# A change to a kernel

A Trainium2 kernel in Tile. Each change is traced through the code before it is run; then its result is given, and at the end why.

## The inputs

From the reference program:

~~~python
D_MODEL = 2048
BATCH = 1
SEQ = 256
DEPTH = 1
D_CONV = D_MODEL // 2
CONV_GROUPS = 16
CONV_WIDTH = 3
D_ATTN = D_MODEL - D_CONV
N_HEADS = 8
HEAD_DIM = D_ATTN // N_HEADS
D_MIX = D_CONV + D_ATTN
D_IN = 4 * D_CONV + 4 * D_ATTN
MOBA_BLOCK = 256
MOBA_TOPK = 3
Q_CHUNK = 64
EPS = 1e-6
CTX_LEN = 256
GRID_W = 64
HEAD_DIM_2 = 64
N_Q_HEADS = D_MODEL // (2 * HEAD_DIM_2)
N_KV_HEADS = N_Q_HEADS // 4
ATTN_WIDTH = N_Q_HEADS * HEAD_DIM_2
KV_WIDTH = N_KV_HEADS * HEAD_DIM_2
POOL_WINDOWS = (2, 4, 8, 16)
POOL_GROUPS = len(POOL_WINDOWS)
POOL_WIDTH = D_MODEL - ATTN_WIDTH
POOL_GROUP_DIM = POOL_WIDTH // POOL_GROUPS
MIX_WIDTH = ATTN_WIDTH + POOL_WIDTH
IN_WIDTH = ATTN_WIDTH + 2 * KV_WIDTH + POOL_WIDTH
D_FF = 4 * D_MODEL
WINDOW = 128
BLOCK = 128
ROPE_BASE = 10000.0
N_MOD = 6
NEG_INF = -1e30
_drawn_inputs = setup_inputs
def setup_inputs(seed=0):
    out = dict(first_inputs(seed))
    for name, value in second_inputs(seed + 1).items():
        if name != "x":
            out[name + "_2"] = value
    return out
def setup_inputs(seed=0):
    import zlib
    import numpy as np
    out = dict(_drawn_inputs(seed))
    spreads = {}
    factors = {'ctx_2': 4.045,
     'norm_attn_w_2': 8.0,
     'norm_mlp_w_2': 7.36,
     'attn_sink_2': 8.0,
     'pool_scale_2': 3.065,
     'final_norm_w_2': 2.915}
    for name, (base, spread) in spreads.items():
        noise = np.random.default_rng([zlib.crc32(name.encode()), seed]).standard_normal(out[name].shape)
        drawn = base * np.exp(spread * noise) if base else spread * noise
        out[name] = __import__('jax').numpy.asarray(drawn.astype(out[name].dtype))
    for name, factor in factors.items():
        out[name] = (out[name] * factor).astype(out[name].dtype)
    return out
~~~

## The kernel

This version passes the check below. Parts that the changes do not touch are left out, as marked.

~~~python
from contextlib import ExitStack
import numpy as np
import concourse.bass as bass
import concourse.tile as tile
from concourse import mybir
from concourse._compat import with_exitstack
F32 = mybir.dt.float32
F32R = mybir.dt.float32r
AF = mybir.ActivationFunctionType
OP = mybir.AluOpType
AX = mybir.AxisListType
PSUM = bass.MemoryType.PSUM
P = 128
S = 256
D = 2048
KT = D // P
DFF = 4 * D
EPS = 1e-6
NEG = -1e30
C_ID, C_TRI, C_ANTI = 0, 128, 256
# ... lines 21 to 32 left out
):
    nc = tc.nc
    mm = nc.tensor.matmul
    x, w_in, w_out = x[0], w_in[0], w_out[0]
# ... lines 37 to 47 stand in the diff
    masks = cp.tile([P, 3 * P], F32R, name="masks")
    ident_r, tri_r, anti_r = masks[:, 0:P], masks[:, P:2 * P], masks[:, 2 * P:]
    ones = cp.tile([P, P], F32, name="ones")
# ... lines 51 to 93 stand in the diff
        nc.vector.tensor_scalar(v, ss, 1.0 / n, EPS, op0=OP.mult, op1=OP.add)
        nc.scalar.activation(s, v, AF.Sqrt)
        nc.vector.reciprocal(s, s)
        t = pool.tile([P, width], F32, tag=tag + "t", name="rt")
        nc.vector.tensor_tensor(t, s, s, op=OP.mult)
        nc.vector.scalar_tensor_tensor(t, t, -0.5, v, op0=OP.mult, op1=OP.mult)
        nc.vector.scalar_tensor_tensor(dst, t, 1.5, s, op0=OP.add, op1=OP.mult)
    def nat_rstd(xt):
# ... lines 102 to 110 stand in the diff
        rstd(r, s2, D, 2, sp, "n")
        return r
    def row_bcast(dst, r):
        ps = aux("rb")
        for t in range(2):
            rb = st.tile([P, 512], F32, tag="junk", name="rbc", bufs=1)[:, 0:P]
            nc.vector.tensor_scalar(rb, ones, r[:, t:t + 1], None, op0=OP.mult)
            mm(ps[:, t * P:(t + 1) * P], rb, ident, start=True, stop=True)
        nc.scalar.copy(dst, ps[:, 0:S])
# ... lines 120 to 126 stand in the diff
                                           op0=OP.mult, op1=OP.mult)
            if sh is not None:
                nc.scalar.activation(act[:, 0, j], t[:, j], AF.Identity, bias=sh[:, k:k + 1])
# ... lines 130 to 140 stand in the diff
            L = st.tile([P, 2, 512], F32R, tag="wL", name="wL", bufs=3)
            split(H, L, raw[:, 2 * i:2 * i + 2])
            halves.append((H, L))
        return halves
    def t_group(ps, halves, act, first, last):
        for k in range(4):
            H, L = halves[k // 2]
            kk = k % 2
            ah, al = act[:, 0, k], act[:, 1, k]
# ... lines 150 to 157 left out
    def n_group(ps, halves, act, first, last):
        for k in range(4):
            H, L = halves[k // 2]
            kk = k % 2
            for t in range(2):
                ah, al = act[:, 0, k, t * P:(t + 1) * P], act[:, 1, k, t * P:(t + 1) * P]
# ... lines 164 to 215 stand in the diff
            ps = aux("tin")
            for j in range(2):
                for t in range(2):
# ... lines 219 to 248 stand in the diff
        sqa = p1.tile([P, S], F32, name="sqa")
        sqc = p1.tile([P, 2 * S], F32, name="sqc")
        def unit(kind, w, c0, acts, name, rate, rows=None):
            ps = psm.tile([P, 2, 512], F32, tag="main", name=name)
            n = len(acts)
# ... lines 254 to 262 stand in the diff
                for hh in range(4):
                    junk = st.tile([P, 512], F32, tag="junk", name="junk", bufs=1)
                    nc.scalar.activation(junk[:, 0:P], ps[:, t, hh * P:(hh + 1) * P], AF.Square,
                                         accum_out=ss[:, 4 * t + hh:4 * t + hh + 1])
            r = sp.tile([P, 8], F32, tag="qr", name="qr")
            rstd(r, ss, P, 8, sp, "q")
            qn = p1.tile([P, 2, 512], F32, tag="w4", name="qn", bufs=4)
# ... lines 270 to 274 left out
            qT = p1.tile([P, 4, S], F32, tag="w4", name=name, bufs=4)
# ... lines 276 to 285 left out
        def attn1(hd, qT, kT, v, hh):
            sc = aux("sc1")
            q0, q1 = qT[:, hh, 0:P], qT[:, hh, P:S]
            mm(sc[:, 0:P], q0, kT[:, hh, 0:P], start=True, stop=False, skip_group_check=True)
            mm(sc[:, 0:P], ident_r, tri_r, start=False, stop=False, skip_group_check=True)
            mm(sc[:, P:3 * P], q1, kT[:, hh, :], start=False, stop=False, skip_group_check=True)
            mm(sc[:, 2 * P:3 * P], ident_r, tri_r, start=False, stop=True, skip_group_check=True)
            mx = sp.tile([P, 2], F32, tag="mx", name="mx")
            nc.vector.reduce_max(mx[:, 0:1], sc[:, 0:P], axis=AX.X)
            nc.vector.reduce_max(mx[:, 1:2], sc[:, P:3 * P], axis=AX.X)
            nm = sp.tile([P, 2], F32, tag="nm", name="nm")
            nc.vector.tensor_scalar(nm, mx, -SC1, None, op0=OP.mult)
            pr = p1.tile([P, 3 * P], F32, tag="pr", name="pr", bufs=2)
            sm = sp.tile([P, 2], F32, tag="sm", name="sm")
            nc.scalar.activation(pr[:, 0:P], sc[:, 0:P], AF.Exp, bias=nm[:, 0:1], scale=SC1, accum_out=sm[:, 0:1])
            nc.scalar.activation(pr[:, P:3 * P], sc[:, P:3 * P], AF.Exp, bias=nm[:, 1:2], scale=SC1, accum_out=sm[:, 1:2])
# ... lines 302 to 312 stand in the diff
            nc.scalar.copy(yaT[:, hd], o[:, 0:S])
            if hd == 0:
                nc.scalar.activation(sqa, o[:, 0:S], AF.Square)
            else:
                sq = p1.tile([P, S], F32, tag="sqt", name="sqt")
                nc.scalar.activation(sq, o[:, 0:S], AF.Square)
                nc.vector.tensor_tensor(sqa, sqa, sq, op=OP.add)
        def mix_act(act, yT, gain_off, rBn, f0, sz):
            t = st.tile([P, 4, S], F32, tag="hs", name="hs", bufs=1)
            for j in range(4):
                nc.vector.scalar_tensor_tensor(t[:, j], yT[:, f0 + j], vt[:, gain_off + f0 + j:gain_off + f0 + j + 1],
                                               rBn, op0=OP.mult, op1=OP.mult)
            nc.vector.tensor_tensor(t, t, sz, op=OP.mult)
# ... lines 326 to 331 stand in the diff
            ps = unit(n_group, w_in, 6144 + 512 * half, h, "v_ps", RATE1)
            v = p1.tile([P, 2, 512], F32, tag="w4", name="v", bufs=4)
# ... lines 334 to 340 stand in the diff
            hc = p1.tile([P, 4, S], F32, tag="w4", name="hc", bufs=4)
            for i in range(2):
                nc.scalar.copy(hc[:, 2 * i:2 * i + 2], ps[:, i].rearrange("p (j s) -> p j s", j=2))
# ... lines 344 to 355 left out
            for i in range(2):
# ... lines 357 to 359 left out
                if half == 0 and i == 0:
                    nc.scalar.activation(sqc, y, AF.Square)
                else:
# ... lines 363 to 372 stand in the diff
                ps = unit(t_group, w_in, c0 + 512 * half, h, "z_ps", RATE1)
                sz = p1.tile([P, 4, S], F32, tag="w4", name="sz", bufs=4)
                for i in range(2):
                    nc.scalar.activation(sz[:, 2 * i:2 * i + 2], ps[:, i].rearrange("p (j s) -> p j s", j=2), AF.Silu)
# ... lines 377 to 404 stand in the diff
            for j in range(2):
                k = 2 * kp + j
                jj = k % 4
                t = p2.tile([P, S], F32, tag="ct", name="ct")
                nc.vector.scalar_tensor_tensor(t, ps[:, j], A_C[:, k:k + 1], rBx, op0=OP.mult, op1=OP.mult)
                nc.scalar.activation(a[:, 0, jj], t, AF.Identity, bias=SH_C[:, k:k + 1])
# ... lines 411 to 424 stand in the diff
        def pair_T(src, pr):
            ps = aux("pairT")
            for t in range(2):
# ... lines 428 to 430 left out
        LO, HI = slice(0, 64), slice(64, P)
        SIDES = ((LO, HI), (HI, LO))
        def rope(dst, ps, t, nh):
            src = ps.rearrange("p (h d) -> p h d", d=64)
            cos = rope_t[:, 0, t].unsqueeze(1).to_broadcast([P, nh, 64])
            m2 = p3.tile([P, 8, 64], F32, tag="t2", name="m2")
# ... lines 437 to 451 left out
        def kv_evac(ps, off, roped):
            kd = p3.tile([P, 2, 8, 64], F32, tag="w4", name="kd")
# ... lines 454 to 459 left out
            cs = slice(off * S, off * S + S)
            for pr in range(2):
                pk = pair_T(kd, pr)
                for i, (own, other) in enumerate(SIDES):
                    g = 2 * pr + i
                    for side in (own, other):
                        nc.scalar.copy(KH[side, g, cs], pk[own])
                        nc.vector.tensor_tensor(KL[side, g, cs], pk[own], KH[own, g, cs].bitcast(F32),
                                                op=OP.subtract)
        ps = unit(n_group, w_in2, 1024, hc_acts, "ckv", RATE3)
# ... lines 470 to 475 stand in the diff
            for t in range(2):
# ... lines 477 to 526 stand in the diff
                ps = unit(n_group, w_in2, 1536 + 512 * half, h2, "u2", RATE3)
                band = pp.tile([P, 2, 2, BW], F32, tag="band", name="band")
                nc.sync.dma_start(band, cst[:, C_BAND0:C_COS].rearrange("p (a g w) -> p a g w", a=2, g=4)[
                    :, :, 2 * half:2 * half + 2])
                pw = pp.tile([P, 2, 2, S], F32, tag="pw", name="pw")
                for gg in range(2):
                    nc.sync.dma_start(pw[:, gg], pool_w_2[0, 2 * half + gg].rearrange("(k p) d -> p k d", p=P))
                u = p3.tile([P, 2, 512], F32, tag="w4", name="u2s")
# ... lines 535 to 538 left out
                for gg in range(2):
                    g = 2 * half + gg
                    pl = aux("pool")
                    for ct in range(2):
# ... lines 543 to 545 left out
                        mm(pl[:, ct * S + S - BW:ct * S + S], u[:, 1, cs], band[:, 1, gg], start=False, stop=ct == 1,
                           skip_group_check=True)
                    pls = p3.tile([P, 2, S], F32, tag="t2", name="pls")
# ... lines 549 to 554 left out
                    for dt in range(2):
                        k = 2 * gg + dt
                        sc_ = vt[:, V_PS + 4 * half + k:V_PS + 4 * half + k + 1]
                        o = pm[:, dt * S:dt * S + S]
# ... lines 559 to 568 stand in the diff
                        xT[:, f], ps[:, j // 2, (j % 2) * S:(j % 2 + 1) * S], G_A[:, f:f + 1], xT[:, f],
                        op0=OP.mult, op1=OP.add)
# ... lines 571 to 584 stand in the diff
        with tc.tile_pool(name="pu", bufs=1) as pu:
            hm = []
            for g in range(4):
                a = pu.tile([P, 2, 4, S], F32R, name=f"hm{g}")
# ... lines 589 to 650 stand in the diff
    c[:, C_ID:C_ID + P] = np.eye(P, dtype=np.float32)
    c[:, C_TRI:C_TRI + P] = np.where(i[None, :] <= i[:, None], 0.0, NEG)
    c[:, C_ANTI:C_ANTI + P] = np.where(i[None, :] >= i[:, None], 0.0, NEG)
# ... lines 654 to 672 left out
_CST = _constants()
# ... lines 674 to 677 left out
def kernel(**inputs):
# ... lines 679 to 682 left out
    for name in _INS:
        a = np.ascontiguousarray(inputs[name])
        arrays[f"in_{name}_dram"] = a
        args.append(nc.dram_tensor(f"in_{name}_dram", a.shape, mybir.dt.from_np(a.dtype), kind="ExternalInput").ap())
    arrays["cst_dram"] = _CST
    args.append(nc.dram_tensor("cst_dram", _CST.shape, F32, kind="ExternalInput").ap())
    args.append(nc.dram_tensor("out_0_dram", (1, S, D), F32, kind="ExternalOutput").ap())
# ... lines 690 to 693 left out
~~~

## The check

Each version is built for the chip and then run in the instruction-level simulator with its race detector on. The run must end, and the outputs must be finite and agree with the reference within bounds. A version can fail by a data race, a semaphore race, a deadlock, NaN or inf, wrong values, a read of memory that it has not written, or a refusal by the build. The simulator fills memory that was never written with NaN and refuses most reads of bytes that still belong to an earlier tile. Tile gives a tile its slot at its first write; tiles of one tag take their slots in the order in which the code first writes them, while other ready work may be reordered; a deadlock over slots is found when the kernel is built.

## Change 1, to the kernel above

~~~diff
--- before.py
+++ after.py
@@ -37,11 +37,12 @@
     ctx_in, w_ada, w_in2, w_out2 = ctx_2[0], w_ada_2[0], w_in_2[0], w_out_2[0]
     w_up, w_down, out = w_mlp_up_2[0], w_mlp_down_2[0], out[0]
     cp = ctx.enter_context(tc.tile_pool(name="cp", bufs=1))
-    sp = ctx.enter_context(tc.tile_pool(name="small", bufs=4))
+    sp = ctx.enter_context(tc.tile_pool(name="small", bufs=3))
     st = ctx.enter_context(tc.tile_pool(name="stream", bufs=4))
     rp = ctx.enter_context(tc.tile_pool(name="resid", bufs=1))
     psm = ctx.enter_context(tc.tile_pool(name="psm", bufs=2, space=PSUM))
-    psx = ctx.enter_context(tc.tile_pool(name="psx", bufs=4, space=PSUM))
+    psx = ctx.enter_context(tc.tile_pool(name="psx", bufs=3, space=PSUM))
+    psa = ctx.enter_context(tc.tile_pool(name="psa", bufs=1, space=PSUM))
     def aux(name):
         return psx.tile([P, 512], F32, tag="aux", name=name)
     ident = cp.tile([P, P], F32, name="ident")
@@ -51,43 +52,45 @@
     vt = cp.tile([P, P], F32, name="vt")
     vt2 = cp.tile([P, 98], F32, name="vt2")
     silc = cp.tile([P, 32], F32, name="silc")
+    sil32 = cp.tile([P, KT, 32], F32, name="sil32")
     nsink = cp.tile([P, 16], F32, name="nsink")
     psink = cp.tile([P, 16], F32, name="psink")
     eps_t = cp.tile([P, 1], F32, name="eps_t")
     mod = cp.tile([P, 8, KT], F32, name="mod")
     xnat = [st.tile([P, D], F32, tag="raw", name=f"xnat{t}") for t in range(2)]
+    warm = cp.tile([P, 1], F32, name="warm")
+    nc.vector.memset(eps_t, EPS)
+    nc.scalar.activation(warm, eps_t, AF.Sqrt)
+    ini_cm = tc.tile_pool(name="ini", bufs=1, side="right")
+    ini = ini_cm.__enter__()
+    c0 = ini.tile([P, 3 * P], F32, name="c0")
+    v1 = ini.tile([P, P], F32, name="v1")
+    v2 = ini.tile([P, P], F32, name="v2")
+    nc.sync.dma_start(c0, cst[:, C_ID:C_ID + 3 * P])
     for t in range(2):
-        nc.sync.dma_start(xnat[t], x[t * P:(t + 1) * P, :])
-    with tc.tile_pool(name="ini", bufs=1) as ini:
-        c0 = ini.tile([P, 3 * P], F32, name="c0")
-        nc.sync.dma_start(c0, cst[:, C_ID:C_ID + 3 * P])
-        v1 = ini.tile([P, P], F32, name="v1")
-        v2 = ini.tile([P, P], F32, name="v2")
-        r = 0
-        for a, n in ((norm_gain, 16), (conv_out_gain, 8), (attn_out_gain, 8),
-                     (conv_w, 24), (norm_attn_w_2, 16), (norm_mlp_w_2, 16),
-                     (pool_scale_2, 8), (c_2, 16)):
-            flat = a[0].rearrange("a (n p) -> (a n) p", p=P) if len(a.shape) == 3 \
-                else a[0].rearrange("(n p) -> n p", p=P)
-            nc.sync.dma_start(v1[r:r + n, :], flat)
-            r += n
-        nc.sync.dma_start(v1[112:128, :], c_ctx_2.rearrange("(n p) -> n p", p=P))
-        nc.sync.dma_start(v2[0:96, :], b_ada_2[0].rearrange("(n p) -> n p", p=P))
-        nc.sync.dma_start(v2[96:97, :], q_norm_gain)
-        nc.sync.dma_start(v2[97:98, :], k_norm_gain)
-        nc.sync.dma_start(psink, attn_sink_2.to_broadcast([P, 16]))
-        nc.vector.memset(ones, 1.0)
-        nc.vector.memset(eps_t, EPS)
-        nc.vector.tensor_copy(ident, c0[:, 0:P])
-        nc.vector.tensor_copy(masks, c0)
-        nc.vector.tensor_scalar(nsink, psink, -1.0, None, op0=OP.mult)
-        pv = aux("pv")
-        nc.tensor.transpose(pv[:, 0:P], v1, ident)
-        nc.tensor.transpose(pv[:, P:P + 98], v2[0:98, :], ident[0:98, 0:98])
-        nc.vector.tensor_copy(vt, pv[:, 0:P])
-        nc.vector.tensor_copy(vt2, pv[:, P:P + 98])
+        for hf in range(2):
+            cs = slice(1024 * hf, 1024 * hf + 1024)
+            nc.sync.dma_start(xnat[t][:, cs], x[t * P:(t + 1) * P, cs])
+    v0 = ini.tile([KT, P], F32, name="v0")
+    ng = cp.tile([P, KT], F32, name="ng")
+    nc.sync.dma_start(v0, norm_gain[0].rearrange("(n p) -> n p", p=P))
+    raw0 = st.tile([P, 4, 512], F32, tag="raw", name="raw0")
+    nc.sync.dma_start(raw0, w_in[0:512, 5120:5632].rearrange("(k p) c -> p k c", p=P))
+    pre = [raw0]
+    nc.vector.memset(v1[0:16], 0.0)
+    r = 16
+    for a, n in ((conv_out_gain, 8), (attn_out_gain, 8),
+                 (conv_w, 24), (norm_attn_w_2, 16), (norm_mlp_w_2, 16),
+                 (pool_scale_2, 8), (c_2, 16)):
+        flat = a[0].rearrange("a (n p) -> (a n) p", p=P) if len(a.shape) == 3 \
+            else a[0].rearrange("(n p) -> n p", p=P)
+        nc.sync.dma_start(v1[r:r + n, :], flat)
+        r += n
+    nc.sync.dma_start(v1[112:128, :], c_ctx_2.rearrange("(n p) -> n p", p=P))
+    nc.vector.memset(ones, 1.0)
+    nc.vector.tensor_copy(ident, c0[:, 0:P])
+    nc.vector.tensor_copy(masks, c0)
     V_NG, V_CG, V_AG, V_CW, V_NA, V_NM, V_PS, V_C = 0, 16, 24, 32, 56, 72, 88, 96
-    nc.scalar.activation(silc, vt[:, V_C:V_C + 32], AF.Silu)
     def rstd(dst, ss, n, width, pool, tag):
         v = pool.tile([P, width], F32, tag=tag + "v", name="rv")
         s = pool.tile([P, width], F32, tag=tag + "s", name="rs")
@@ -102,9 +105,13 @@
         ss = sp.tile([P, 2, 4], F32, tag="nss", name="nss")
         for t in range(2):
             for j in range(4):
-                junk = st.tile([P, 512], F32, tag="junk", name="junk", bufs=1)
-                nc.scalar.activation(junk, xt[t][:, j * 512:(j + 1) * 512], AF.Square,
-                                     accum_out=ss[:, t, j:j + 1])
+                xs, o = xt[t][:, j * 512:(j + 1) * 512], ss[:, t, j:j + 1]
+                if j % 2 == 0:
+                    junk = st.tile([P, 512], F32, tag="junk", name="junk", bufs=1)
+                    nc.scalar.activation(junk, xs, AF.Square, accum_out=o)
+                else:
+                    junk = st.tile([P, 1024], F32, tag="hs", name="junk", bufs=1)[:, 0:512]
+                    nc.vector.scalar_tensor_tensor(junk, xs, 1.0, xs, op0=OP.mult, op1=OP.mult, accum_out=o)
         s2 = sp.tile([P, 2], F32, tag="ns2", name="ns2")
         nc.vector.reduce_sum(s2, ss, axis=AX.X)
         r = sp.tile([P, 2], F32, tag="nr", name="nr")
@@ -120,7 +127,7 @@
     def split(H, L, src):
         nc.scalar.copy(H, src)
         nc.vector.tensor_tensor(L, src, H.bitcast(F32), op=OP.subtract)
-    def hsplit(act, src, a, rB, sh, kts):
+    def hsplit(act, src, a, rB, sh, kts, fine=False):
         t = st.tile([P, 4, S], F32, tag="hs", name="hs", bufs=1)
         for j, k in enumerate(kts):
             nc.vector.scalar_tensor_tensor(t[:, j], src[:, j], a[:, k:k + 1], rB,
@@ -130,11 +137,16 @@
                 nc.vector.scalar_tensor_tensor(act[:, 1, j], t[:, j], sh[:, k:k + 1],
                                                act[:, 0, j].bitcast(F32),
                                                op0=OP.add, op1=OP.subtract)
-        if sh is None:
+            elif fine:
+                split(act[:, 0, j], act[:, 1, j], t[:, j])
+        if sh is None and not fine:
             split(act[:, 0], act[:, 1], t)
     def wgroup(w, r0, c0):
-        raw = st.tile([P, 4, 512], F32, tag="raw", name="raw")
-        nc.sync.dma_start(raw, w[r0:r0 + 512, c0:c0 + 512].rearrange("(k p) c -> p k c", p=P))
+        if pre:
+            raw = pre.pop()
+        else:
+            raw = st.tile([P, 4, 512], F32, tag="raw", name="raw")
+            nc.sync.dma_start(raw, w[r0:r0 + 512, c0:c0 + 512].rearrange("(k p) c -> p k c", p=P))
         halves = []
         for i in range(2):
             H = st.tile([P, 2, 512], F32R, tag="wH", name="wH", bufs=3)
@@ -164,52 +176,70 @@
                 mm(ps[:, t], ah, H[:, kk], start=first and k == 0, stop=False)
                 mm(ps[:, t], ah, L[:, kk], start=False, stop=False)
                 mm(ps[:, t], al, H[:, kk], start=False, stop=last and k == 3)
-    ada_q = []
-    def ada_prepare(pools):
-        def gen():
-            for ch, both in ((0, True), (1, True), (2, False), (3, False), (4, False), (5, False)):
-                acc = [pools[i].tile([P, D], F32, tag=f"acc{i}", name=f"acc{i}") for i in range(2 if both else 1)]
-                for k in range(KT):
-                    w = st.tile([P, D], F32, tag="raw", name="wada")
-                    nc.sync.dma_start(w, w_ada[k * P:(k + 1) * P, ch * D:(ch + 1) * D])
-                    for i, a in enumerate(acc):
-                        s = silc[:, 16 * i + k:16 * i + k + 1]
-                        if k == 0:
-                            nc.vector.tensor_scalar(a, w, s, None, op0=OP.mult)
-                        else:
-                            nc.vector.scalar_tensor_tensor(a, w, s, a, op0=OP.mult, op1=OP.add)
-                    if k < KT - 1:
-                        yield
-                for i, a in enumerate(acc):
-                    ada_finish(ch, i, a)
-                yield
-        return gen()
-    def ada_finish(ch, who, acc):
-        ps = aux("adas")
-        for j in range(4):
-            mm(ps[32 * j:32 * j + 32, :], ones[:, 0:32], acc[:, j * 512:(j + 1) * 512],
-               start=True, stop=True)
-        sb = st.tile([P, 512], F32, tag="adasb", name="adasb", bufs=1)
-        nc.scalar.copy(sb, ps)
-        pt = aux("adat")
-        for b in range(4):
-            nc.tensor.transpose(pt[:, b * P:(b + 1) * P], sb[:, b * P:(b + 1) * P], ident)
-        slot = {(0, 0): 0, (1, 0): 1, (0, 1): 2, (1, 1): 3, (2, 0): 4, (3, 0): 5, (4, 0): 6, (5, 0): 7}[(ch, who)]
-        m = mod[:, slot]
-        nc.vector.tensor_tensor(
-            m.rearrange("p (j b) -> p b j", j=4),
-            pt.rearrange("p (b j r) -> p b j r", b=4, j=4)[:, :, :, 0],
-            vt2[:, ch * KT:(ch + 1) * KT].rearrange("p (j b) -> p b j", j=4), op=OP.add)
-        if ch in (1, 4):
-            g = V_NA if ch == 1 else V_NM
-            nc.vector.scalar_tensor_tensor(m, m, 1.0, vt[:, g:g + KT], op0=OP.add, op1=OP.mult)
-    SH_A, A_A, SH_C, A_C, G_A, SH_M, A_M, G_M = [mod[:, i] for i in range(8)]
-    ada_budget = [0.0]
-    def ada_tick(gen, rate):
-        ada_budget[0] += rate
-        while ada_budget[0] >= 1.0:
-            ada_budget[0] -= 1.0
-            next(gen, None)
+    def ada_gen(pool, chunks, on_pe):
+        for ch in chunks:
+            if on_pe:
+                ps = psa.tile([P, 512], F32, tag="ada", name="adaps")
+            else:
+                acc = pool.tile([P, D], F32, tag="acc", name="acc")
+            for k in range(KT):
+                w = st.tile([P, D], F32, tag="raw", name="wada")
+                nc.sync.dma_start(w, w_ada[k * P:(k + 1) * P, ch * D:(ch + 1) * D])
+                if on_pe:
+                    for j in range(4):
+                        mm(ps[32 * j:32 * j + 32, :], sil32[:, k], w[:, j * 512:(j + 1) * 512],
+                           start=k == 0, stop=k == KT - 1)
+                elif k == 0:
+                    nc.vector.tensor_scalar(acc, w, silc[:, 0:1], None, op0=OP.mult)
+                else:
+                    nc.vector.scalar_tensor_tensor(acc, w, silc[:, k:k + 1], acc, op0=OP.mult, op1=OP.add)
+                if k < KT - 1:
+                    yield
+            if not on_pe:
+                ps = psa.tile([P, 512], F32, tag="ada", name="adas")
+                for j in range(4):
+                    mm(ps[32 * j:32 * j + 32, :], ones[:, 0:32], acc[:, j * 512:(j + 1) * 512],
+                       start=True, stop=True)
+            sb = st.tile([P, 512], F32, tag="adasb", name="adasb", bufs=1)
+            nc.scalar.copy(sb, ps)
+            pt = psa.tile([P, 512], F32, tag="ada", name="adat")
+            for b in range(4):
+                nc.tensor.transpose(pt[:, b * P:(b + 1) * P], sb[:, b * P:(b + 1) * P], ident)
+            for who in range(2 if on_pe else 1):
+                m = mod[:, ch + 6 * who]
+                nc.vector.tensor_tensor(
+                    m.rearrange("p (j b) -> p b j", j=4),
+                    pt.rearrange("p (b j r) -> p b j r", b=4, j=4)[:, :, :, who],
+                    vt2[:, ch * KT:(ch + 1) * KT].rearrange("p (j b) -> p b j", j=4), op=OP.add)
+                if ch in (1, 4):
+                    g = V_NA if ch == 1 else V_NM
+                    nc.vector.scalar_tensor_tensor(m, m, 1.0, vt[:, g:g + KT], op0=OP.add, op1=OP.mult)
+            yield
+    SH_A, A_A, G_A, SH_M, A_M, G_M, SH_C, A_C = [mod[:, i] for i in range(8)]
+    ada_budget, ada_done = {"pe": 0.0, "dve": 0.0}, {"pe": 0, "dve": 0}
+    tasks, active = [], []
+    def tick(rate):
+        for g in list(active):
+            if next(g, "end") == "end":
+                active.remove(g)
+        if tasks:
+            g = tasks.pop(0)
+            if next(g, "end") != "end":
+                active.append(g)
+        for e, rt in zip(("pe", "dve"), rate):
+            ada_budget[e] += rt
+            while ada_budget[e] >= 1.0:
+                ada_budget[e] -= 1.0
+                ada_step(e)
+    def ada_step(e):
+        if next(ada[e], "end") != "end":
+            ada_done[e] += 1
+    def ada_until(e, steps):
+        while ada_done[e] < steps:
+            ada_step(e)
+    def flush():
+        while tasks or active:
+            tick((0, 0))
     xT = rp.tile([P, KT, S], F32, name="xT")
     def transpose_in(src, tts, dst_fn):
         for kp in range(KT // 2):
@@ -219,30 +249,60 @@
                     nc.tensor.transpose(ps[:, j * S + t * P:j * S + (t + 1) * P],
                                         src[t][:, (2 * kp + j) * P:(2 * kp + j + 1) * P], ident)
             dst_fn(kp, ps.rearrange("p (j s) -> p j s", j=2))
-    def sq_rstdB(sq_acc, rB, n):
-        m = sq_acc.shape[1] // S
+    def sq_rstdB(sqs, rB, n):
+        sl = [q[:, i * S:(i + 1) * S] for q in sqs for i in range(q.shape[1] // S)]
         ps = aux("ssb")
-        for i in range(m):
-            mm(ps[:, 0:S], ones, sq_acc[:, i * S:(i + 1) * S], start=i == 0, stop=i == m - 1)
+        for i, q in enumerate(sl):
+            mm(ps[:, 0:S], ones, q, start=i == 0, stop=i == len(sl) - 1)
         rstd(rB, ps[:, 0:S], n, S, st1, "b")
     st1 = ctx.enter_context(tc.tile_pool(name="st1", bufs=1))
-    acc1_cm = tc.tile_pool(name="acc1", bufs=1, side="right")
-    ada = ada_prepare([rp, acc1_cm.__enter__()])
+    ada = {"pe": ada_gen(rp, (0, 1), True), "dve": ada_gen(rp, (2, 3, 4, 5), False)}
     act_cm = tc.tile_pool(name="act", bufs=6)
     ap_ = act_cm.__enter__()
     def new_act(name):
         return ap_.tile([P, 2, 4, S], F32R, tag="act", name=name)
+    def square_sum(pool, tpool, xs, n, i, sqs):
+        if n == 0 and i == 0:
+            sqs.append(pool.tile([P, 2 * S], F32, name="sq0"))
+            nc.scalar.activation(sqs[0], xs, AF.Square)
+        elif n == 3:
+            sqs.append(pool.tile([P, 2 * S], F32, name=f"sql{i}"))
+            nc.scalar.activation(sqs[-1], xs, AF.Square)
+        else:
+            sq = tpool.tile([P, 2 * S], F32, tag="t2", name="sq")
+            nc.scalar.activation(sq, xs, AF.Square)
+            nc.vector.tensor_tensor(sqs[0], sqs[0], sq, op=OP.add)
+    def put_x(kp, ps):
+        (nc.scalar.copy if kp % 2 else nc.vector.tensor_copy)(xT[:, 2 * kp:2 * kp + 2], ps)
     r0 = nat_rstd(xnat)
+    transpose_in(xnat, 2, put_x)
+    pv = aux("pv")
+    nc.tensor.transpose(pv[:, 0:KT], v0, ident[0:KT, 0:KT])
+    nc.vector.tensor_copy(ng, pv[:, 0:KT])
     rB = st1.tile([P, S], F32, tag="rB", name="rB0")
     row_bcast(rB, r0)
-    def put_x(kp, ps):
-        nc.scalar.copy(xT[:, 2 * kp:2 * kp + 2], ps)
-    transpose_in(xnat, 2, put_x)
     h = []
     for g in range(4):
         a = new_act(f"h{g}")
-        hsplit(a, xT[:, 4 * g:4 * g + 4], vt[:, V_NG:V_NG + KT], rB, None, range(4 * g, 4 * g + 4))
+        hsplit(a, xT[:, 4 * g:4 * g + 4], ng, rB, None, range(4 * g, 4 * g + 4), g == 0)
         h.append(a)
+    def late_vectors():
+        nc.sync.dma_start(v2[0:96, :], b_ada_2[0].rearrange("(n p) -> n p", p=P))
+        nc.sync.dma_start(v2[96:97, :], q_norm_gain)
+        nc.sync.dma_start(v2[97:98, :], k_norm_gain)
+        nc.sync.dma_start(psink, attn_sink_2.to_broadcast([P, 16]))
+        nc.vector.tensor_scalar(nsink, psink, -1.0, None, op0=OP.mult)
+        pv = aux("pv2")
+        nc.tensor.transpose(pv[:, 0:98], v2[0:98, :], ident[0:98, 0:98])
+        nc.vector.tensor_copy(vt2, pv[:, 0:98])
+        nc.tensor.transpose(pv[:, P:2 * P], v1, ident)
+        nc.vector.tensor_copy(vt, pv[:, P:2 * P])
+        nc.scalar.activation(silc, vt[:, V_C:V_C + 32], AF.Silu)
+        nc.vector.memset(sil32, 0.0)
+        for i in range(2):
+            nc.vector.tensor_copy(sil32[:, :, i], silc[:, 16 * i:16 * i + 16])
+        yield
+    tasks.append(late_vectors())
     with tc.tile_pool(name="p1", bufs=1) as p1:
         yaT = p1.tile([P, 8, S], F32, name="yaT")
         ycT = p1.tile([P, 8, S], F32, name="ycT")
@@ -254,9 +314,9 @@
             for g in range(n):
                 halves = wgroup(w, (rows[g] if rows else g) * 512, c0)
                 kind(ps, halves, acts[g], g == 0, g == n - 1)
-                ada_tick(ada, rate)
+                tick(rate)
             return ps
-        RATE1 = 0.56
+        RATE1 = (0.55, 0.3)
         def qk_evac(ps, gain_col, name):
             ss = sp.tile([P, 8], F32, tag="qss", name="qss")
             for t in range(2):
@@ -302,11 +362,13 @@
             nc.vector.reciprocal(sm, sm)
             nc.vector.tensor_scalar(pr[:, 0:P], pr[:, 0:P], sm[:, 0:1], None, op0=OP.mult)
             nc.vector.tensor_scalar(pr[:, P:3 * P], pr[:, P:3 * P], sm[:, 1:2], None, op0=OP.mult)
+            yield
             pt = aux("pt1")
             for b in range(3):
                 nc.tensor.transpose(pt[:, b * P:(b + 1) * P], pr[:, b * P:(b + 1) * P], ident)
             pT = p1.tile([P, 3 * P], F32, tag="pT", name="pT", bufs=2)
             nc.vector.tensor_copy(pT, pt[:, 0:3 * P])
+            yield
             o = aux("o1")
             mm(o[:, 0:S], v[:, 0, hh * P:(hh + 1) * P], pT[:, 0:S], start=True, stop=False, skip_group_check=True)
             mm(o[:, P:S], v[:, 1, hh * P:(hh + 1) * P], pT[:, S:S + P], start=False, stop=True, skip_group_check=True)
@@ -326,6 +388,8 @@
             split(act[:, 0], act[:, 1], t)
         for half in range(2):
             ps = unit(n_group, w_in, 5120 + 512 * half, h, "k_ps", RATE1)
+            if half == 0:
+                ini_cm.__exit__(None, None, None)
             kT = qk_evac(ps, 97, "kT")
             ps = unit(n_group, w_in, 4096 + 512 * half, h, "q_ps", RATE1)
             qT = qk_evac(ps, 96, "qT")
@@ -334,7 +398,7 @@
             for t in range(2):
                 nc.scalar.copy(v[:, t], ps[:, t])
             for hh in range(4):
-                attn1(4 * half + hh, qT, kT, v, hh)
+                tasks.append(attn1(4 * half + hh, qT, kT, v, hh))
         for half in range(2):
             f0 = 4 * half
             ps = unit(t_group, w_in, 512 * half, h, "hc_ps", RATE1)
@@ -363,10 +427,11 @@
                     sq = p1.tile([P, 2 * S], F32, tag="sqt2", name="sqt2")
                     nc.scalar.activation(sq, y, AF.Square)
                     nc.vector.tensor_tensor(sqc, sqc, sq, op=OP.add)
+        flush()
         rBa = p1.tile([P, S], F32, name="rBa")
-        sq_rstdB(sqa, rBa, D // 2)
+        sq_rstdB([sqa], rBa, D // 2)
         rBc = p1.tile([P, S], F32, name="rBc")
-        sq_rstdB(sqc, rBc, D // 2)
+        sq_rstdB([sqc], rBc, D // 2)
         y = [None] * 4
         for which, c0, yT, goff, rBn in ((1, 7168, yaT, V_AG, rBa), (0, 3072, ycT, V_CG, rBc)):
             for half in range(2):
@@ -377,28 +442,25 @@
                 a = new_act("ya")
                 mix_act(a, yT, goff, rBn, 4 * half, sz)
                 y[2 * which + half] = a
-    RATE2 = 0.8
+    RATE2 = (0, 0.2)
     with tc.tile_pool(name="p2", bufs=1) as p2:
-        sq2 = p2.tile([P, 2 * S], F32, name="sq2")
-        def acc_sq(pool, sq2, xs, first, tag):
-            if first:
-                nc.scalar.activation(sq2, xs, AF.Square)
-            else:
-                sq = pool.tile([P, 2 * S], F32, tag=tag, name="sq")
-                nc.scalar.activation(sq, xs, AF.Square)
-                nc.vector.tensor_tensor(sq2, sq2, sq, op=OP.add)
-        cnat = [st.tile([P, D], F32, tag="raw", name=f"cnat{t}") for t in range(2)]
-        for n in range(4):
-            ps = unit(t_group, w_out, 512 * n, [y[2], y[3], y[0], y[1]], "wo_ps", RATE2, rows=(2, 3, 0, 1))
-            for i in range(2):
-                xs = xT[:, 4 * n + 2 * i:4 * n + 2 * i + 2]
-                nc.vector.tensor_tensor(xs, ps[:, i].rearrange("p (j s) -> p j s", j=2), xs, op=OP.add)
-                acc_sq(p2, sq2, xs, n == 0 and i == 0, "sq")
+        sqs = []
+        cnat = [p2.tile([P, D], F32, name=f"cnat{t}") for t in range(2)]
         for t in range(2):
             nc.sync.dma_start(cnat[t], ctx_in[t * P:(t + 1) * P, :])
+        def w_out_part(acts, rows, last):
+            for n in range(4):
+                ps = unit(t_group, w_out, 512 * n, acts, "wo_ps", RATE2, rows=rows)
+                for i in range(2):
+                    xs = xT[:, 4 * n + 2 * i:4 * n + 2 * i + 2]
+                    nc.vector.tensor_tensor(xs, ps[:, i].rearrange("p (j s) -> p j s", j=2), xs, op=OP.add)
+                    if last:
+                        square_sum(p2, p2, xs, n, i, sqs)
+        w_out_part(y[2:4], (2, 3), False)
         rc = nat_rstd(cnat)
         rBx = p2.tile([P, S], F32, name="rBx")
         row_bcast(rBx, rc)
+        ada_until("pe", 32)
         hc_acts = [new_act(f"hc{g}") for g in range(4)]
         def put_c(kp, ps):
             a = hc_acts[kp // 2]
@@ -411,14 +473,14 @@
                 nc.vector.scalar_tensor_tensor(a[:, 1, jj], t, SH_C[:, k:k + 1], a[:, 0, jj].bitcast(F32),
                                                op0=OP.add, op1=OP.subtract)
         transpose_in(cnat, 2, put_c)
+        w_out_part(y[0:2], (0, 1), True)
         rB2 = st1.tile([P, S], F32, tag="rB", name="rB2")
-        sq_rstdB(sq2, rB2, D)
-    acc1_cm.__exit__(None, None, None)
-    RATE3 = 0.8
+        sq_rstdB(sqs, rB2, D)
+    RATE3 = (0, 0.5)
     with tc.tile_pool(name="p3", bufs=1) as p3:
         KH = p3.tile([P, 4, 512], F32R, name="KH")
         KL = p3.tile([P, 4, 512], F32R, name="KL")
-        QA = p3.tile([P, 16, S], F32R, name="QA")
+        QA = [None] * 4
         vw = p3.tile([P, 2, 2, S], F32, name="vw")
         rope_t = p3.tile([P, 2, 2, 64], F32, name="rope_t")
         nc.sync.dma_start(rope_t.rearrange("p a t d -> p (a t d)"), cst[:, C_COS:C_END])
@@ -470,6 +532,50 @@
         kv_evac(ps, 1, False)
         ps = unit(n_group, w_in2, 1024, h2, "kv", RATE3)
         kv_evac(ps, 0, True)
+        pair_pT = {}
+        def attn2(hq):
+            g, i, pair = hq // 4, hq % 2, hq // 2
+            prs = []
+            for t in range(2):
+                sc = aux("sc2")
+                q = QA[g][:, hq % 4, t * P:(t + 1) * P]
+                mm(sc, q, KH[:, g], start=True, stop=False, skip_group_check=True)
+                mm(sc, q[SIDES[i][0]], KL[SIDES[i][0], g], start=False, stop=False, skip_group_check=True)
+                blk = sc[:, P:S] if t == 0 else sc[:, 0:P]
+                mm(blk, ident_r, tri_r if t == 0 else anti_r, start=False, stop=True, skip_group_check=True)
+                mx = sp.tile([P, 1], F32, tag="mx2", name="mx2")
+                nc.vector.reduce_max(mx, sc, axis=AX.X)
+                nm = sp.tile([P, 1], F32, tag="nm2", name="nm2")
+                nc.vector.tensor_scalar(nm, mx, -0.125, nsink[:, hq:hq + 1], op0=OP.mult, op1=OP.min)
+                pr = p3.tile([P, 512], F32, tag="pr2", name="pr2", bufs=3)
+                sm = sp.tile([P, 2], F32, tag="sm2", name="sm2")
+                nc.scalar.activation(pr, sc, AF.Exp, bias=nm, scale=0.125, accum_out=sm[:, 0:1])
+                nc.scalar.activation(sm[:, 1:2], nm, AF.Exp, bias=psink[:, hq:hq + 1])
+                rs = sp.tile([P, 1], F32, tag="rs2", name="rs2")
+                nc.vector.tensor_tensor(rs, sm[:, 0:1], sm[:, 1:2], op=OP.add)
+                nc.vector.reciprocal(rs, rs)
+                nc.vector.tensor_scalar(pr, pr, rs, None, op0=OP.mult)
+                prs.append(pr)
+            yield
+            pT = p3.tile([P, 4, S], F32, tag="pT2", name="pT2", bufs=2)
+            for t in range(2):
+                pt = aux("pt2")
+                for b in range(4):
+                    nc.tensor.transpose(pt[:, b * P:(b + 1) * P], prs[t][:, b * P:(b + 1) * P], ident)
+                nc.scalar.copy(pT[:, :, t * P:(t + 1) * P], pt.rearrange("p (b s) -> p b s", b=4))
+            pair_pT[hq] = pT
+            yield
+            if i == 0:
+                return
+            pTs = (pair_pT.pop(hq - 1), pair_pT.pop(hq))
+            o = aux("o2")
+            for b in range(4):
+                vv = vw[:, b // 2, b % 2, g * 64:(g + 1) * 64]
+                for ii in range(2):
+                    mm(o[64 * ii:64 * ii + 64, 0:S], vv, pTs[ii][:, b], start=b == 0, stop=b == 3)
+            a = mixa[pair // 4]
+            split(a[:, 0, pair % 4], a[:, 1, pair % 4], o[:, 0:S])
+        mixa = [None, None]
         for half in range(2):
             ps = unit(n_group, w_in2, 512 * half, h2, "q2", RATE3)
             qd = p3.tile([P, 2, 8, 64], F32, tag="w4", name="qd")
@@ -477,50 +583,15 @@
                 rope(qd[:, t], ps[:, t], t, 8)
             for pr in range(4):
                 pq = pair_T(qd, pr)
+                if pr % 2 == 0:
+                    QA[2 * half + pr // 2] = p3.tile([P, 4, S], F32R, tag="QA", name="QA", bufs=3)
+                qa = QA[2 * half + pr // 2]
                 for i, (own, other) in enumerate(SIDES):
-                    hq = 8 * half + 2 * pr + i
-                    nc.scalar.copy(QA[own, hq], pq[own])
-                    nc.vector.tensor_tensor(QA[other, hq], pq[own], QA[own, hq].bitcast(F32), op=OP.subtract)
-        mixa = [new_act(f"mixa{i}") for i in range(2)]
-        def attn2(pair):
-            g = pair // 2
-            pTs = []
-            for i in range(2):
-                hq = 2 * pair + i
-                pT = p3.tile([P, 4, S], F32, tag="pT2", name="pT2", bufs=2)
-                for t in range(2):
-                    sc = aux("sc2")
-                    q = QA[:, hq, t * P:(t + 1) * P]
-                    mm(sc, q, KH[:, g], start=True, stop=False, skip_group_check=True)
-                    mm(sc, q[SIDES[i][0]], KL[SIDES[i][0], g], start=False, stop=False, skip_group_check=True)
-                    blk = sc[:, P:S] if t == 0 else sc[:, 0:P]
-                    mm(blk, ident_r, tri_r if t == 0 else anti_r, start=False, stop=True, skip_group_check=True)
-                    mx = sp.tile([P, 1], F32, tag="mx2", name="mx2")
-                    nc.vector.reduce_max(mx, sc, axis=AX.X)
-                    nm = sp.tile([P, 1], F32, tag="nm2", name="nm2")
-                    nc.vector.tensor_scalar(nm, mx, -0.125, nsink[:, hq:hq + 1], op0=OP.mult, op1=OP.min)
-                    pr = p3.tile([P, 512], F32, tag="pr2", name="pr2", bufs=2)
-                    sm = sp.tile([P, 2], F32, tag="sm2", name="sm2")
-                    nc.scalar.activation(pr, sc, AF.Exp, bias=nm, scale=0.125, accum_out=sm[:, 0:1])
-                    nc.scalar.activation(sm[:, 1:2], nm, AF.Exp, bias=psink[:, hq:hq + 1])
-                    rs = sp.tile([P, 1], F32, tag="rs2", name="rs2")
-                    nc.vector.tensor_tensor(rs, sm[:, 0:1], sm[:, 1:2], op=OP.add)
-                    nc.vector.reciprocal(rs, rs)
-                    nc.vector.tensor_scalar(pr, pr, rs, None, op0=OP.mult)
-                    pt = aux("pt2")
-                    for b in range(4):
-                        nc.tensor.transpose(pt[:, b * P:(b + 1) * P], pr[:, b * P:(b + 1) * P], ident)
-                    nc.vector.tensor_copy(pT[:, :, t * P:(t + 1) * P], pt.rearrange("p (b s) -> p b s", b=4))
-                pTs.append(pT)
-            o = aux("o2")
-            for b in range(4):
-                vv = vw[:, b // 2, b % 2, g * 64:(g + 1) * 64]
-                for i in range(2):
-                    mm(o[64 * i:64 * i + 64, 0:S], vv, pTs[i][:, b], start=b == 0, stop=b == 3)
-            a = mixa[pair // 4]
-            split(a[:, 0, pair % 4], a[:, 1, pair % 4], o[:, 0:S])
-        for pair in range(8):
-            attn2(pair)
+                    hq = (2 * pr + i) % 4
+                    nc.scalar.copy(qa[own, hq], pq[own])
+                    nc.vector.tensor_tensor(qa[other, hq], pq[own], qa[own, hq].bitcast(F32), op=OP.subtract)
+            mixa[half] = new_act(f"mixa{half}")
+            tasks += [attn2(8 * half + i) for i in range(8)]
         mixp = [None, None]
         with tc.tile_pool(name="pp", bufs=1) as pp:
             for half in range(2):
@@ -559,10 +630,17 @@
                         nc.scalar.activation(a[:, 0, k], o, AF.Copy, scale=sc_)
                         nc.vector.scalar_tensor_tensor(a[:, 1, k], o, sc_, a[:, 0, k].bitcast(F32),
                                                        op0=OP.mult, op1=OP.subtract)
-        sq3 = p3.tile([P, 2 * S], F32, tag="w4", name="sq3")
+        sqs = []
+        pq_cm = tc.tile_pool(name="pq", bufs=1)
+        pq_ = pq_cm.__enter__()
         for part, acts, rows in ((0, mixp, (2, 3)), (1, mixa, (0, 1))):
+            if part == 1:
+                flush()
+            ada_until("dve", 16)
             for n in range(4):
-                ps = unit(t_group, w_out2, 512 * n, acts, "wo2", RATE3, rows=rows)
+                if part == 1 and n == 2:
+                    ada_until("dve", 48)
+                ps = unit(t_group, w_out2, 512 * n, acts, "wo2", (0, 0.7 if part == 0 else 0.9 if n < 2 else 0), rows=rows)
                 for j in range(4):
                     f = 4 * n + j
                     nc.vector.scalar_tensor_tensor(
@@ -571,14 +649,10 @@
                 if part == 1:
                     for i in range(2):
                         xs = xT[:, 4 * n + 2 * i:4 * n + 2 * i + 2]
-                        if n == 0 and i == 0:
-                            nc.scalar.activation(sq3, xs, AF.Square)
-                        else:
-                            sq = p3.tile([P, 2 * S], F32, tag="t2", name="sq3t")
-                            nc.scalar.activation(sq, xs, AF.Square)
-                            nc.vector.tensor_tensor(sq3, sq3, sq, op=OP.add)
+                        square_sum(pq_, p3, xs, n, i, sqs)
         rB3 = st1.tile([P, S], F32, tag="rB", name="rB3")
-        sq_rstdB(sq3, rB3, D)
+        sq_rstdB(sqs, rB3, D)
+        pq_cm.__exit__(None, None, None)
     act_cm.__exit__(None, None, None)
     with tc.tile_pool(name="hid", bufs=1) as hp:
         hidden = [hp.tile([P, 4, S], F32, name=f"hid{i}") for i in range(16)]
@@ -589,62 +663,77 @@
                 hsplit(a, xT[:, 4 * g:4 * g + 4], A_M, rB3, SH_M, range(4 * g, 4 * g + 4))
                 hm.append(a)
             for n in range(16):
-                ps = unit(t_group, w_up, 512 * n, hm, "up", 0.6)
+                ps = unit(t_group, w_up, 512 * n, hm, "up", (0, 0.3 if n else 0))
                 for i in range(2):
                     o = ps[:, i].rearrange("p (j s) -> p j s", j=2)
                     hs_ = hidden[n][:, 2 * i:2 * i + 2]
                     nc.scalar.activation(hs_, o, AF.Relu)
                     nc.scalar.activation(hs_, hs_, AF.Square)
-            for _ in range(100):
-                if next(ada, "end") == "end":
-                    break
+            ada_until("dve", 64)
         with tc.tile_pool(name="pd", bufs=1) as pd:
             x3 = [pd.tile([P, D], F32, name=f"x3{t}") for t in range(2)]
-            for t in range(2):
+            gB = pd.tile([P, D], F32, name="gB")
+            def prepare():
+                for t in range(2):
+                    for kq in range(4):
+                        ps = aux("x3t")
+                        for j in range(4):
+                            nc.tensor.transpose(ps[:, j * P:(j + 1) * P], xT[:, 4 * kq + j, t * P:(t + 1) * P], ident)
+                        nc.scalar.copy(x3[t][:, kq * 512:(kq + 1) * 512], ps)
+                        yield
                 for kq in range(4):
-                    ps = aux("x3t")
+                    ps = aux("gB")
                     for j in range(4):
-                        nc.tensor.transpose(ps[:, j * P:(j + 1) * P], xT[:, 4 * kq + j, t * P:(t + 1) * P], ident)
-                    nc.scalar.copy(x3[t][:, kq * 512:(kq + 1) * 512], ps)
-            gB = pd.tile([P, D], F32, name="gB")
-            for kq in range(4):
-                ps = aux("gB")
-                for j in range(4):
-                    k = 4 * kq + j
-                    gb = st.tile([P, 512], F32, tag="junk", name="rbc", bufs=1)[:, 0:P]
-                    nc.vector.tensor_scalar(gb, ones, G_M[:, k:k + 1], None, op0=OP.mult)
-                    mm(ps[:, j * P:(j + 1) * P], gb, ident, start=True, stop=True)
-                nc.scalar.copy(gB[:, kq * 512:(kq + 1) * 512], ps)
+                        k = 4 * kq + j
+                        gb = st.tile([P, 512], F32, tag="junk", name="rbc", bufs=1)[:, 0:P]
+                        nc.vector.tensor_scalar(gb, ones, G_M[:, k:k + 1], None, op0=OP.mult)
+                        mm(ps[:, j * P:(j + 1) * P], gb, ident, start=True, stop=True)
+                    nc.scalar.copy(gB[:, kq * 512:(kq + 1) * 512], ps)
+                    yield
+            tasks += [iter(())] * 2 + [prepare()]
             ss = sp.tile([P, 2, 4], F32, tag="fss", name="fss")
             for n in range(4):
                 ps = psm.tile([P, 2, 512], F32, tag="main", name="dn")
-                for g in range(16):
-                    a = pd.tile([P, 2, 4, S], F32R, tag="da", name="da", bufs=2)
-                    split(a[:, 0], a[:, 1], hidden[g])
-                    halves = wgroup(w_down, 512 * g, 512 * n)
-                    n_group(ps, halves, a, g == 0, g == 15)
                 cs = slice(512 * n, 512 * n + 512)
                 fw = pd.tile([P, 512], F32, tag="fw", name="fw")
                 nc.sync.dma_start(fw, final_norm_w_2.rearrange("(a d) -> a d", a=1)[:, cs].to_broadcast([P, 512]))
+                for g in range(16):
+                    halves = wgroup(w_down, 512 * g, 512 * n)
+                    acts = []
+                    for i in range(2):
+                        a = (pd if g % 2 else hp).tile([P, 2, 2, S], F32R, tag="da", name="da", bufs=2)
+                        split(a[:, 0], a[:, 1], hidden[g][:, 2 * i:2 * i + 2])
+                        acts.append(a)
+                    for t, k in ([(t, k) for t in range(2) for k in range(4)] if n == 3 and g == 15 else
+                                 [(t, k) for k in range(4) for t in range(2)]):
+                        H, L = halves[k // 2]
+                        kk = k % 2
+                        ah, al = [acts[k // 2][:, i, kk, t * P:(t + 1) * P] for i in range(2)]
+                        mm(ps[:, t], ah, H[:, kk], start=g == 0 and k == 0, stop=False)
+                        mm(ps[:, t], ah, L[:, kk], start=False, stop=False)
+                        mm(ps[:, t], al, H[:, kk], start=False, stop=g == 15 and k == 3)
+                    tick((0, 0))
                 for t in range(2):
-                    m = pd.tile([P, 512], F32, tag="dm", name="dm")
+                    xs = x3[t][:, cs]
+                    m = st.tile([P, 1024], F32, tag="hs", name="dm", bufs=1)[:, 0:512]
                     nc.vector.tensor_tensor(m, ps[:, t], gB[:, cs], op=OP.mult)
-                    nc.vector.tensor_tensor(x3[t][:, cs], x3[t][:, cs], m, op=OP.add)
+                    nc.vector.tensor_tensor(xs, xs, m, op=OP.add)
                     junk = st.tile([P, 512], F32, tag="junk", name="junk", bufs=1)
-                    nc.scalar.activation(junk, x3[t][:, cs], AF.Square, accum_out=ss[:, t, n:n + 1])
-                    nc.vector.tensor_tensor(x3[t][:, cs], x3[t][:, cs], fw, op=OP.mult)
-            s2 = sp.tile([P, 2], F32, tag="ns2", name="ns2")
-            nc.vector.reduce_sum(s2, ss, axis=AX.X)
-            r = sp.tile([P, 2], F32, tag="nr", name="nr")
-            rstd(r, s2, D, 2, sp, "n")
-            for t in range(2):
-                for hf in range(2):
-                    cs = slice(1024 * hf, 1024 * hf + 1024)
-                    if hf:
-                        nc.scalar.activation(x3[t][:, cs], x3[t][:, cs], AF.Copy, scale=r[:, t:t + 1])
-                    else:
-                        nc.vector.tensor_scalar(x3[t][:, cs], x3[t][:, cs], r[:, t:t + 1], None, op0=OP.mult)
-                    nc.sync.dma_start(out[t * P:(t + 1) * P, cs], x3[t][:, cs])
+                    nc.scalar.activation(junk, xs, AF.Square, accum_out=ss[:, t, n:n + 1])
+                    if n < 3:
+                        nc.vector.tensor_tensor(xs, xs, fw, op=OP.mult)
+                        continue
+                    s1 = sp.tile([P, 1], F32, tag="ns1", name="ns1")
+                    nc.vector.reduce_sum(s1, ss[:, t], axis=AX.X)
+                    r = sp.tile([P, 1], F32, tag="nr1", name="nr1")
+                    rstd(r, s1, D, 1, sp, "f")
+                    rows = slice(t * P, (t + 1) * P)
+                    nc.scalar.activation(x3[t][:, 0:512], x3[t][:, 0:512], AF.Copy, scale=r)
+                    nc.sync.dma_start(out[rows, 0:512], x3[t][:, 0:512])
+                    nc.vector.tensor_scalar(x3[t][:, 512:1536], x3[t][:, 512:1536], r, None, op0=OP.mult)
+                    nc.sync.dma_start(out[rows, 512:1536], x3[t][:, 512:1536])
+                    nc.vector.scalar_tensor_tensor(xs, xs, r, fw, op0=OP.mult, op1=OP.mult)
+                    nc.sync.dma_start(out[rows, cs], xs)
 def _constants():
     c = np.zeros((P, C_END), np.float32)
     i = np.arange(P)
~~~

### Trace

1. Hunks in order.
- Pools: `sp` 4→3 slots, `psx` 4→3, new PSUM pool `psa` (1 slot).
- Start: new `sil32`, `warm`, `ng`, `v0`, `raw0` (tag "raw"); `ini` stays open on the right side; `v1[0:16]` is zeroed.
- `nat_rstd`: odd j on VectorE with `accum_out`, junk on tag "hs".
- `hsplit`: `fine` path. `wgroup`: pops `pre`.
- `ada_gen`: chunks 0,1 on TensorE, 2..5 on VectorE, tag "ada"; new `mod` order; `tick`, `tasks`, `flush`.
- `sq_rstdB` takes lists; `square_sum`; `late_vectors` deferred.
- `attn1` becomes a generator; `ini` closes after the first `k_ps`.
- p2: `cnat` in p2, `w_out` in two parts.
- p3: `QA` tag with 3 slots, `attn2` generator per head, "pr2" 3 slots, pool `pq`.
- MLP: `prepare`, "da" in `pd` and `hp`, tail rewritten.

2. PSUM banks: "main" 2 × 2 banks, "aux" 3, "ada" 1: 8 of 8. In `ada_gen`, `pt` takes the slot after `nc.scalar.copy(sb, ps)` reads `ps`, so no cycle. The dve generator uses "ada" only inside one step (its k=15). The pe generator holds `ps` across yields, so does a dve finish fall inside a pe chunk?

3. Ticks in p1: 6 attention units, the conv units, 4 z units, 4 ticks each. The conv unit lines are partly left out; columns 0..3071 give 6 units, so 64 ticks. Each chunk is 16 steps. Pe step 16 falls at tick 30 (0.55×30=16.5), step 32 at tick 59. Dve step 16 falls at tick 54 (0.3×54=16.2; 0.3×53=15.9). At tick 54 pe has done int(29.7)=29 steps: chunk 1 has k=0..12 written into "adaps", which was first written at step 17, tick 31.

4. Follow it. At tick 54 the dve step runs `ps = psa.tile([P, 512], F32, tag="ada", name="adas")` and its `mm`. The one slot is held by "adaps" until `nc.scalar.copy(sb, ps)` of pe step 32, written later in code. First writes of the tag are in code order: adaps(1), adas, adat(dve), adat(pe). So adas waits for the release of adaps(1). That needs k=13..15 matmuls, which need `wada` tiles on tag "raw" and the copy into "adasb".

5. Can adaps(1) be released? "adasb" has `bufs=1`. Code order of first writes: sb of the dve finish (tick 54), then sb of the pe finish (tick 59). The dve `nc.scalar.copy(sb, ps)` reads adas, which needs the slot of adaps(1). The last reader of adaps(1) is the pe `nc.scalar.copy(sb, ps)`, which is the first write of the later "adasb" tile. That write comes after the first write of the dve sb tile, by tag order, and with one slot also after its release. The cycle: adas needs adaps(1) freed; freeing needs pe sb written; pe sb needs dve sb written and released; dve sb needs adas. Reordering ready work cannot break it.

6. Test the tick count, since the finding rests on it. Both budgets grow in the same `tick(rate)` with `RATE1 = (0.55, 0.3)`, and `flush` ticks add 0. So dve step 16 at RATE1 tick 54 always meets pe at 29 steps, provided p1 has at least 54 rated ticks. Printed units: k, q, v ×2 halves = 6, `hc_ps` ×2, `z_ps` ×4 = 12 units, 48 ticks. The other conv units stand in left-out lines. If only 48 ticks ran, pe would hold 26 steps, still in chunk 1, and dve 14 with budget 0.4; `w_out_part(y[2:4], ...)` adds 8×0.2=1.6, reaching step 16 at or near its last tick, before `ada_until("pe", 32)`. With 14 units (56 ticks) tick 54 is reached. `D_IN = 4 * D_CONV + 4 * D_ATTN` with the printed offsets 0, 3072, 4096, 5120, 6144, 7168 leaves 1024 and 2048 for the other four units, so 64 ticks agree with the constants.

7. Check the step count per chunk. `if k < KT - 1: yield` gives 15 yields, the final `yield` one more. Step 16 runs k=15 and the finish; step 17 allocates the next `ps` and writes k=0. For dve, step 16 runs k=15 of chunk 2 with the adas allocation. This agrees with `ada_until("dve", 16)` before `G_A` is read. Step 3 stands.

8. Start order. Tick 1 runs `late_vectors` first; pe's first step is tick 2 (1.1), dve's tick 4 (1.2), so `sil32` and `silc` are written before their reads. `vt2` is written before `qk_evac(ps, 97, "kT")`. `v1[0:16]` is zeroed before the transpose. `v2` rows 0..97 are written and only those are read. `raw0` covers `w_in[0:512, 5120:5632]`, the first `wgroup` call. "raw" holds xnat0, xnat1, raw0 and one free slot.

9. `attn1` deferral against tag "w4" (4 slots). Half 0: qn, kT, qn, qT, v; the four heads start on ticks 13..16 in the next `k_ps` unit and end by tick 18. Half 1's qn and kT need two slots while kT, qT, v are live: qn takes the fourth slot at tick 16; kT waits for old kT, last read in the first phase of head 3 at tick 16, earlier in code. Lines 270 to 274 and 276 to 285 are left out. No cycle shows. `o` and `sc` stay within one phase each.

10. `attn2`. "pr2": per tick head h-1 transposes its two `prs` before head h writes two; 3 slots suffice. "pT2" with 2 slots: in one tick the odd head's last phase precedes the next even head's `pT`, by `active` order. `QA` with 3 slots: QA[3] is written after half 1's 4 ticks, which start heads 0..3, the only readers of QA[0]. `mixa[half] = new_act` comes before its tasks.

11. Mod slots: `ch + 6 * who` gives 0,1,6,7 for pe and 2..5 for dve, matching the new name order. `pt[..., who]` picks row `who` of each 32-block, filled from `sil32[:, :, i]`. Each j writes its own quadrant, and the Trainium skill, "PSUM — Partial Sum Buffer", states that groups in different quadrants of one bank are independent.

12. Tail. `prepare` starts at tick 3 and has 12 yields, ending by tick 15, before `gB` and `x3` are read after g=15. `xs` at n=3 is scaled by `r` and `fw` once; columns 0:1536 already carry `fw`. The SBUF total cannot be formed from the printed lines; `cnat` (16 KiB), `pq` (6 KiB) and "da" in `hp` add space, `acc1` and part of `QA` remove it.

13. Weighing. The slot cycle of step 5 between "ada" and "adasb" follows from `RATE1` on every schedule and is found when the kernel is built. A refusal for SBUF space or for the new `accum_out` form is possible but not shown. The forecast is a deadlock over the single `psa` slot.

Verdict before the run: it deadlocks (chance of passing: 7 in 100).

### Result

The version deadlocked.

~~~text
DeadlockException: Deadlock detected!
Tile band_7127 (needed by I-7128, InstDMACopy from kernel.py::600) is waiting for a slot of tag 'band' (without tag= or offset=, a tile's tag is its name) of pool 'pp' (bufs=1); all of that tag's slots are held by band_6740.
Tile pw_7129 (needed by I-7130, InstDMACopy from kernel.py::604) is waiting for a slot of tag 'pw' (without tag= or offset=, a tile's tag is its name) of pool 'pp' (bufs=1); all of that tag's slots are held by pw_6742.
Tile adas_3583 (needed by I-3584, InstMatmult from kernel.py::201) is waiting for a slot of tag 'ada' of pool 'psa' (bufs=1); all of that tag's slots are held by adaps_2054.
Tile acc_3795 (needed by I-3798, InstTensorScalarPtr from kernel.py::193) is waiting for a slot of tag 'acc' (without tag= or offset=, a tile's tag is its name) of pool 'resid' (bufs=1); all of that tag's slots are held by acc_423.
Tile raw_4503 (needed by I-4504, InstDMACopy from kernel.py::149) is waiting for a slot of tag 'raw' (without tag= or offset=, a tile's tag is its name) of pool 'stream' (bufs=4); all of that tag's slots are held by wada_3796, wada_4061, wada_4238, wada_4497.
Tile tin_4821 (needed by I-4822, InstMatmult from kernel.py::249) is waiting for a slot of tag 'aux' of pool 'psx' (bufs=3); all of that tag's slots are held by tin_4782, tin_4795, tin_4808.
If the tiles on a line above must be live at the same time, raise bufs= for their tag or give some of them another tag.
  line 779, in kernel: with tile.TileContext(nc) as tc:
~~~

## Trying a fix

Steps 3 to 5 found this: `adas_3583` (I-3584) needs the one "ada" slot that `adaps_2054` keeps across yields, while its release waits on "adasb" behind `adas`. Both tiles of the dve finish, `adas` and `adat`, must leave `psa`; `aux` tiles never live across a yield.

~~~diff
--- before.py
+++ after.py
@@ -197,5 +197,5 @@
                     yield
             if not on_pe:
-                ps = psa.tile([P, 512], F32, tag="ada", name="adas")
+                ps = aux("adas")
                 for j in range(4):
                     mm(ps[32 * j:32 * j + 32, :], ones[:, 0:32], acc[:, j * 512:(j + 1) * 512],
@@ -203,5 +203,5 @@
             sb = st.tile([P, 512], F32, tag="adasb", name="adasb", bufs=1)
             nc.scalar.copy(sb, ps)
-            pt = psa.tile([P, 512], F32, tag="ada", name="adat")
+            pt = aux("adat")
             for b in range(4):
                 nc.tensor.transpose(pt[:, b * P:(b + 1) * P], sb[:, b * P:(b + 1) * P], ident)
~~~

Only "adaps" tiles remain in `psa`, so a dve finish inside a pe chunk can fill and free "adasb" first. PSUM stays at 4 + 3 + 1 banks. A finish takes two of three "aux" slots, and the printed "aux" tiles are released before the next tick, so no release lies later in the code. Deadlock over "ada" is gone; wrong values or a data race hidden behind the failed build remain the main risk. Chance of passing: 77 in 100.

The patched version passed the check.

The run confirms that the cycle over "ada" is gone and that nothing behind it fails the check; the patched version was not run on a chip. The patch cures the fault. "must leave `psa`" is too strong: a dve rate in `RATE1` that puts its finish after the pe chunks would also avoid the overlap. That rate was not run. The patch gives up keeping the finishes apart from the `aux` ring. A dve finish now takes two `aux` slots and a pe finish one, for its `adat`; the cycle did not require the pe `adat` to move. That no `aux` tile lives across a tick rests partly on lines left out of the listing.

## Why change 1 failed

The deciding rule is Tile's: tiles of one tag are first written in code order, and a one-slot tag passes on only after the last use of its holder. The kernel before the change also had "adasb" with one slot, but its `ada_finish` took both PSUM tiles from `aux` within one step, and no PSUM tile of the modulation lived across a yield.

On a chip. The build stops while the instructions are being ordered, so no program exists and nothing reaches a chip.

The trace in hindsight. Steps 3 to 5 decided it; ticks 30, 31, 54 and 59 and the 29 pe steps (k=0..12) recount correctly. Steps 3 and 6 inferred the 64 ticks from the printed constants and column offsets, because some lines with conv units are left out; the message confirms the overlap of the two tiles, not that count. The "adasb" edge of step 5 is not printed in the message. Step 9 rested partly on left-out lines of `qk_evac`. The doubts of steps 12 and 13, SBUF space and the `accum_out` form, are settled for the check: the patched version keeps both and passes.

To carry over. When a change interleaves generators in a Tile kernel, list each tag they share and run the step rates to see whether one allocates while all of the tag's slots are held across a yield. If so, check whether any work that the holder's release still needs must first get a tile that, by the code order or the slots of a shared tag, waits on the blocked generator. Here that work was the holder's last reader, and the tile was its "adasb".
